# A change to a kernel

A Trainium2 kernel in Tile. Each change is traced through the code before it is run; then its result is given, and at the end why.

## The inputs

From the reference program:

~~~python
D_MODEL = 1024
BATCH = 1
SEQ = 512
DEPTH = 2
MEM_TOKENS = 256
GRID_W = 64
A_HEADS = 4
A_HEAD_DIM = D_MODEL // 8
A_WIDTH = A_HEADS * A_HEAD_DIM
A_CONV = 5
A_CHUNK = 128
B_HEADS = 8
B_HEAD_DIM = D_MODEL // 16
B_WIDTH = B_HEADS * B_HEAD_DIM
NA_ROWS = 8
NA_COLS = 16
C_HEADS = 8
C_HEAD_DIM = D_MODEL // 16
C_WIDTH = C_HEADS * 2 * C_HEAD_DIM
Q_BLOCK = 128
X_HEADS = 4
X_HEAD_DIM = D_MODEL // X_HEADS
FFN_HIDDEN = -(-8 * D_MODEL // (3 * 256)) * 256
ROPE_THETA = 10000.0
LN_EPS = 1e-5
DEEPNORM_ALPHA = (2 * DEPTH) ** 0.25
DEEPNORM_BETA = (8 * DEPTH) ** -0.25
N_EVEN = (DEPTH + 1) // 2
N_ODD = DEPTH // 2
EVEN_IN = 4 * A_WIDTH + 4 * A_HEADS + 3 * B_WIDTH
STATE_NEG = -1e30
HALF = D_MODEL // 2
HGRN_HEADS = 4
HGRN_DIM = HALF // HGRN_HEADS
HGRN_CHUNK = 64
FOX_HEADS = 8
FOX_DIM = HALF // FOX_HEADS
LRU_WIDTH = HALF
LRU_BLOCKS = 8
LRU_BLOCK_DIM = LRU_WIDTH // LRU_BLOCKS
LRU_C = 8.0
CONV_WIDTH = 4
SB_HEADS = 8
SB_DIM = HALF // SB_HEADS
EPS = 1e-5
def setup_inputs(seed=0):
    out = dict(first_inputs(seed))
    for name, value in second_inputs(seed + 1).items():
        if name != "x":
            out[name + "_2"] = value
    return out
def setup_inputs(seed=0):
    import zlib
    import numpy as np
    out = dict(_drawn_inputs(seed))
    spreads = {}
    factors = {'even_rpb': 25.489,
     'odd_lambda': 8.0,
     'odd_subln_g': 8.0,
     'ev_fox_bf_2': 64.0,
     'hgrn_lb_2': 5.585,
     'ev_hgrn_norm_g_2': 33.103,
     'od_conv_b_2': 3.782,
     'od_gate_a_b_2': 63.76,
     'od_gate_x_b_2': 22.004}
    for name, (base, spread) in spreads.items():
        noise = np.random.default_rng([zlib.crc32(name.encode()), seed]).standard_normal(out[name].shape)
        drawn = base * np.exp(spread * noise) if base else spread * noise
        out[name] = __import__('jax').numpy.asarray(drawn.astype(out[name].dtype))
    for name, factor in factors.items():
        out[name] = (out[name] * factor).astype(out[name].dtype)
    return out
~~~

## The kernel

This version passes the check below. Parts that the changes do not touch are left out, as marked.

~~~python
import math
from contextlib import ExitStack
import numpy as np
import concourse.bass as bass
from concourse import mybir
F32 = mybir.dt.float32
F32R = mybir.dt.float32r
U8 = mybir.dt.uint8
AF = mybir.ActivationFunctionType
ALU = mybir.AluOpType
AX = mybir.AxisListType
PSUM = bass.MemoryType.PSUM
P = 128
S = 512
D = 1024
KT = 8
MEM = 256
FF = 2816
FT = FF // P
DN_ALPHA = (2 * 2) ** 0.25
LN_EPS = 1e-5
LAM_INIT = 0.8 - 0.6 * math.exp(-0.3 * 1)
FPARTS = (8, 7, 7)
NEG = -1e30
LEVELS = (64, 32, 16, 8, 4, 2, 1)
def _blocks_a(w):
    k, n = w.shape
    return np.ascontiguousarray(
        w.reshape(k // P, P, n // P, P).transpose(2, 1, 0, 3)
    ).reshape(n // P, P, k)
def _blocks_b(w):
    k, n = w.shape
    nb = n // 512
    return np.ascontiguousarray(
        w.reshape(k // 256, 2, P, nb, 512).transpose(3, 0, 2, 1, 4)
    ).reshape(nb * (k // 256), P, 1024)
def _cols(v):
    return np.ascontiguousarray(v.reshape(-1, P).T)
# ... lines 39 to 67 left out
    nb = np.zeros((8, P, 3, 256), np.float32)
    for kind, (qc0, kcol) in enumerate(NA_KINDS()):
# ... lines 70 to 82 left out
        kv = f["mem_wkv"][l]
# ... lines 84 to 86 left out
    def ffn(pre, gu, dn):
        a = _blocks_a(gu)
        o[pre + "_gu"] = a
        off = 0
        for n, t in enumerate(FPARTS):
            o[f"{pre}_d{n}"] = _blocks_a(dn[off * P : (off + t) * P])
            off += t
# ... lines 94 to 96 left out
    lnp = [(f["ln_g"][l, j], f["ln_b"][l, j]) for l in range(2) for j in range(3)]
# ... lines 98 to 121 left out
    def diag_pairs(g):
        r = np.zeros((4, P, P), np.float32)
        for n in range(8):
            s = 64 * (n % 2)
            r[n // 2, s : s + 64, s : s + 64] = g[n]
        return np.ascontiguousarray(r.transpose(1, 0, 2)).reshape(P, 512)
# ... lines 128 to 136 left out
def NA_KINDS():
    edge = np.concatenate([np.arange(8), np.arange(56, 64)])
    left = np.concatenate([edge, np.arange(8, 24)])
    mid = np.arange(8, 40)
    right = np.concatenate([np.arange(40, 56), edge])
    return ((0, left), (16, mid), (48, right))
# ... lines 143 to 156 left out
    for kind, (qc0, kcol) in enumerate(NA_KINDS()):
# ... lines 158 to 172 left out
        right = (t // h) % 2
# ... lines 174 to 179 left out
class Prog:
    def __init__(self, ctx, tc, a):
        self.tc, self.nc, self.a = tc, tc.nc, a
        nc = tc.nc
        self.cp = ctx.enter_context(tc.tile_pool(name="cst", bufs=1))
        self.st = ctx.enter_context(tc.tile_pool(name="state", bufs=1))
        self.wp = ctx.enter_context(tc.tile_pool(name="wts", bufs=4))
        self.ps = ctx.enter_context(tc.tile_pool(name="ps", bufs=4, space=PSUM))
        st = self.st
        self.XF = [st.tile([P, S], F32, name=f"xf{k}") for k in range(KT)]
        self.XH = [st.tile([P, S], F32R, name=f"xh{k}") for k in range(KT)]
        self.XL = [st.tile([P, S], F32R, name=f"xl{k}") for k in range(KT)]
        self.AO = [st.tile([P, S], F32, name=f"ao{k}") for k in range(KT)]
        cp = self.cp
        def load(name, shape, src):
            t = cp.tile(shape, F32, name="k_" + name)
            nc.gpsimd.dma_start(out=t, in_=src)
            return t
# ... lines 198 to 203 left out
        self.lnp = load("lnp", [P, 160], a["lnp"])
        rt = cp.tile([P, 4 * P], F32R, name="k_r")
# ... lines 206 to 210 left out
        ones = cp.tile([P, 3 * P], F32, name="k_ones")
        nc.vector.memset(ones[:, 0:P], 1.0 / D)
        nc.vector.memset(ones[:, P : 2 * P], 1.0 / P)
        nc.vector.memset(ones[:, 2 * P : 3 * P], -1.0)
        self.ones_d, self.ones_p = ones[:, 0:P], ones[:, P : 2 * P]
        nr = cp.tile([P, P], F32R, name="k_nr")
        nc.vector.tensor_copy(nr, ones[:, 2 * P : 3 * P])
        self.mones_r = nr
        cc = cp.tile([P, 4], F32, name="k_cc")
        nc.vector.memset(cc[:, 0:1], LN_EPS)
        nc.vector.memset(cc[:, 1:2], 1.0)
        self.eps, self.one = cc[:, 0:1], cc[:, 1:2]
        self.kv = {}
    def mm(self, tag="mm"):
        return self.ps.tile([P, S], F32, name="p_" + tag, tag=tag, bufs={"mm": 2, "sc": 4, "tp": 2}[tag])
    def four(self):
        return [self.mm("mm"), self.mm("mm"), self.mm("tp"), self.mm("tp")]
    def split(self, hi, lo, src, scale=1.0):
        nc = self.nc
        nc.scalar.activation(hi, src, AF.Copy, scale=scale)
        if scale == 1.0:
            nc.vector.tensor_tensor(lo, src, hi.bitcast(F32), ALU.subtract)
        else:
            nc.vector.scalar_tensor_tensor(lo, src, scale, hi.bitcast(F32), ALU.mult, ALU.subtract)
    def mm3(self, out, w, x, start, stop):
        nc = self.nc
        (wh, wl), (xh, xl) = w, x
        nc.tensor.matmul(out, wh, xh, start=start, stop=False)
        nc.tensor.matmul(out, wh, xl, start=False, stop=False)
        nc.tensor.matmul(out, wl, xh, start=False, stop=stop)
    def fetch(self, src, n=1024):
        nc = self.nc
        raw = self.wp.tile([P, 1024], F32, name="w_raw", tag="w_raw", bufs=3)
        hi = self.wp.tile([P, 1024], F32R, name="w_hi", tag="w_hi", bufs=4)
        lo = self.wp.tile([P, 1024], F32R, name="w_lo", tag="w_lo", bufs=4)
        nc.sync.dma_start(out=raw[:, :n], in_=src)
        self.split(hi[:, :n], lo[:, :n], raw[:, :n])
        return hi, lo
    def block_a(self, w, ps, xh, xl, c0=0, c1=S, kts=None):
        n = len(xh)
        for k in range(n):
            ws = slice(k * P, (k + 1) * P)
            self.mm3(ps[:, c0:c1], (w[0][:, ws], w[1][:, ws]), (xh[k][:, c0:c1], xl[k][:, c0:c1]), k == 0, k == n - 1)
    def proj_a(self, src, evac, halves=False, tags=("mm",)):
        nb = len(src)
        if not halves:
            for n, s in enumerate(src):
                w = self.fetch(s)
                ps = self.mm(tags[n % len(tags)])
                self.block_a(w, ps, self.XH, self.XL)
                evac(n, ps, 0, S)
            return
        ws = [self.fetch(s) for s in src]
        pss = self.four()[:nb]
        for c0 in (0, 256):
            for n in range(nb):
                self.block_a(ws[n], pss[n], self.XH, self.XL, c0, c0 + 256)
                evac(n, pss[n], c0, c0 + 256)
    def proj_b(self, src, lhs, ntile, evac):
        pss = self.four()[:ntile]
        for j in range(4):
            w = self.fetch(src[j])
            for t in range(ntile):
                for i in range(2):
                    k = 2 * j + i
                    ws = slice(i * 512, (i + 1) * 512)
                    self.mm3(pss[t], lhs(k, t), (w[0][:, ws], w[1][:, ws]), k == 0, k == 7)
        for t in range(ntile):
            evac(t, pss[t])
    def x_tile(self, k, t):
        c = slice(t * P, (t + 1) * P)
        return self.XH[k][:, c], self.XL[k][:, c]
    def add_partial(self, m, ps, first):
        nc = self.nc
        if first:
            nc.vector.scalar_tensor_tensor(self.XF[m], self.XF[m], DN_ALPHA, ps, ALU.mult, ALU.add)
        else:
            nc.vector.tensor_tensor(self.XF[m], self.XF[m], ps, ALU.add)
    def close_sublayer(self, src, hs, ls, first, ln, last=False):
        nc, tc = self.nc, self.tc
        n = len(hs)
        g0 = ln * 16
        with tc.tile_pool(name="ln", bufs=2, reuse_waits="tile") as lp:
            def statistics(c, sm, sq):
                st = self.mm("tp")
                nc.tensor.matmul(st[:, 0:256], self.ones_d, sm, start=True, stop=True)
                nc.tensor.matmul(st[:, 256:512], self.ones_d, sq, start=True, stop=True)
                r = lp.tile([P, 256], F32, name="ln_r", tag="ln_r")
                mu = lp.tile([P, 256], F32, name="ln_m", tag="ln_m")
                nc.scalar.activation(r, st[:, 0:256], AF.Square)
                nc.scalar.activation(mu, st[:, 0:256], AF.Copy)
                nc.vector.tensor_tensor(r, st[:, 256:512], r, ALU.subtract)
                nc.vector.tensor_scalar(r, r, 0.0, None, ALU.max)
                nc.scalar.activation(r, r, AF.Ln, bias=self.eps)
                nc.scalar.activation(r, r, AF.Exp, scale=-0.5)
                return mu, r
            def norm(m, c, mu, r, eng):
                g, b = self.lnp[:, g0 + m : g0 + m + 1], self.lnp[:, g0 + 8 + m : g0 + 9 + m]
                t = lp.tile([P, 256], F32, name="ln_t", tag="ln_t", bufs=8)
                eng.tensor_tensor(t, self.XF[m][:, c], mu, ALU.subtract)
                nc.vector.scalar_tensor_tensor(t, t, g, r, ALU.mult, ALU.mult)
                if not last:
                    nc.scalar.activation(self.XH[m][:, c], t, AF.Identity, bias=b)
                    nc.vector.scalar_tensor_tensor(
                        self.XL[m][:, c], t, b, self.XH[m][:, c].bitcast(F32), ALU.add, ALU.subtract
                    )
                return lambda: nc.scalar.activation(self.XF[m][:, c], t, AF.Identity, bias=b)
            held, stats = {}, None
            for half in range(2):
                c = slice(half * 256, half * 256 + 256)
                order = list(range(8)) if half == 0 else list(range(7, -1, -1))
                sm = lp.tile([P, 256], F32, name="ln_s", tag="ln_s")
                sq = lp.tile([P, 256], F32, name="ln_q", tag="ln_q")
                prev = None
                for at, m in enumerate(order):
                    w = held.get(m) if half == 1 and at < 4 else None
                    if w is None:
                        w = self.fetch(src[m], n * P)
                    held[m] = w
                    ps = self.mm(("mm", "sc")[at % 2])
                    self.block_a(w, ps, hs, ls, half * 256, half * 256 + 256)
                    if first:
                        nc.vector.scalar_tensor_tensor(
                            self.XF[m][:, c], self.XF[m][:, c], DN_ALPHA, ps[:, c], ALU.mult, ALU.add
                        )
                    else:
                        nc.vector.tensor_tensor(self.XF[m][:, c], self.XF[m][:, c], ps[:, c], ALU.add)
                    x2 = lp.tile([P, 256], F32, name="ln_x2", tag="ln_x2", bufs=3)
                    nc.scalar.activation(x2, self.XF[m][:, c], AF.Square)
                    eng = nc.vector if at == 7 else nc.gpsimd
                    if at == 1:
                        eng.tensor_tensor(sm, self.XF[order[0]][:, c], self.XF[m][:, c], ALU.add)
                        eng.tensor_tensor(sq, prev, x2, ALU.add)
                    elif at > 1:
                        eng.tensor_tensor(sm, sm, self.XF[m][:, c], ALU.add)
                        eng.tensor_tensor(sq, sq, x2, ALU.add)
                    prev = x2
                    if half == 1:
                        norm(at, slice(0, 256), *stats, nc.vector)()
                stats = statistics(c, sm, sq)
            rest = [norm(m, c, *stats, nc.gpsimd if m in (2, 5) else nc.vector) for m in range(8)]
            for f in rest:
                f()
    def close_mixer(self, src, ln):
        for k in range(KT):
            self.split(self.XH[k], self.XL[k], self.AO[k])
        self.close_sublayer(src, self.XH, self.XL, True, ln)
    def ffn(self, pre, ln, last=False):
        nc, tc, a = self.nc, self.tc, self.a
        with tc.tile_pool(name="ffn", bufs=2, reuse_waits="tile") as fp:
            off = 0
            for part, nt in enumerate(FPARTS):
                hs, ls = [], []
                for t in range(nt):
                    hs.append(fp.tile([P, S], F32R, name="f_h", tag="f_h", bufs=11))
                    ls.append(fp.tile([P, S], F32R, name="f_l", tag="f_l", bufs=11))
                def evac(n, ps, c0, c1, keep={}):
                    t = n // 2
                    c = slice(c0, c1)
                    if n % 2 == 0:
                        s = fp.tile([P, S], F32, name="f_s", tag="f_s", bufs=3)
                        nc.scalar.activation(s[:, c], ps[:, c], AF.Silu)
                        keep[t, c0] = s
                    else:
                        s = keep.pop((t, c0))
                        nc.vector.tensor_tensor(s[:, c], s[:, c], ps[:, c], ALU.mult)
                        self.split(hs[t][:, c], ls[t][:, c], s[:, c])
                src = []
                for t in range(nt):
                    src += [a[pre + "_gu"][off + t], a[pre + "_gu"][FT + off + t]]
                if part == 0:
                    self.proj_a(src[:4], evac, halves=True)
                    self.proj_a(src[4:], lambda n, ps, c0, c1: evac(n + 4, ps, c0, c1), tags=("mm", "sc"))
                else:
                    self.proj_a(src, evac, tags=("mm", "sc"))
                off += nt
                d = a[f"{pre}_d{part}"]
                if part < len(FPARTS) - 1:
                    for m in range(8):
                        w = self.fetch(d[m], nt * P)
                        ps = self.mm(("mm", "sc")[m % 2])
                        self.block_a(w, ps, hs, ls)
                        self.add_partial(m, ps, part == 0)
                else:
                    self.close_sublayer([d[m] for m in range(8)], hs, ls, False, ln, last)
    def mem_kv(self, l, pool):
        nc, tc, a = self.nc, self.tc, self.a
        w = a[f"w_x{l}"]
        kh = [pool.tile([P, MEM], F32R, name=f"m_kh{m}", tag=f"m_kh{m}", bufs=1) for m in range(8)]
        kl = [pool.tile([P, MEM], F32R, name=f"m_kl{m}", tag=f"m_kl{m}", bufs=1) for m in range(8)]
        v = [pool.tile([P, D], F32, name=f"m_v{t}", tag=f"m_v{t}", bufs=1) for t in range(2)]
        with tc.tile_pool(name="mem", bufs=1, side="right") as mp:
            mh, ml = [], []
            for k in range(KT):
                r = mp.tile([P, MEM], F32, name="mm_r", tag="mm_r", bufs=3)
                nc.sync.dma_start(out=r, in_=a["memT"][k])
                mh.append(mp.tile([P, MEM], F32R, name=f"mm_h{k}"))
                ml.append(mp.tile([P, MEM], F32R, name=f"mm_l{k}"))
                self.split(mh[k], ml[k], r)
            for m in range(8):
                wb = self.fetch(w[m])
                ps = self.mm()
                self.block_a(wb, ps, mh, ml, 0, MEM)
                self.split(kh[m], kl[m], ps[:, :MEM])
            for nb in range(2):
                def evac(t, ps, nb=nb):
                    nc.vector.tensor_copy(v[t][:, nb * 512 : nb * 512 + 512], ps)
                self.proj_b(
                    w[8 + 4 * nb : 12 + 4 * nb],
                    lambda k, t: (mh[k][:, t * P : t * P + P], ml[k][:, t * P : t * P + P]),
                    2,
                    evac,
                )
        self.kv[l] = (kh, kl, v)
    def normalise(self, p, rs, n):
        nc = self.nc
        nc.vector.reciprocal(rs, rs)
        for t in range(n):
            nc.vector.tensor_scalar(p[:, t, :], p[:, t, :], rs[:, t : t + 1], None, ALU.mult)
    def cross(self, l, ln):
        nc, tc, a = self.nc, self.tc, self.a
        w = a[f"w_x{l}"]
        kh, kl, v = self.kv[l]
        with tc.tile_pool(name="xa", bufs=2, reuse_waits="tile") as xp:
            for h in range(4):
                qh = [xp.tile([P, S], F32R, name="x_qh", tag=f"x_qh{j}") for j in range(2)]
                ql = [xp.tile([P, S], F32R, name="x_ql", tag=f"x_ql{j}") for j in range(2)]
                def evac(n, ps, c0, c1):
                    self.split(qh[n][:, c0:c1], ql[n][:, c0:c1], ps[:, c0:c1], scale=1.0 / 16)
                self.proj_a([w[16 + 2 * h], w[17 + 2 * h]], evac, halves=(h == 0))
                p = xp.tile([P, 4, MEM], F32, name="x_p", tag="x_p")
                st = xp.tile([P, 8], F32, name="x_st", tag="x_st")
                for t in range(4):
                    if t % 2 == 0:
                        ps = self.mm("sc")
                    o = ps[:, (t % 2) * MEM : (t % 2) * MEM + MEM]
                    ts = slice(t * P, t * P + P)
                    for j in range(2):
                        m = 2 * h + j
                        self.mm3(o, (qh[j][:, ts], ql[j][:, ts]), (kh[m], kl[m]), j == 0, j == 1)
                    nc.vector.tensor_reduce(st[:, t : t + 1], o, AX.X, ALU.max, negate=True)
                    nc.scalar.activation(
                        p[:, t, :], o, AF.Exp, bias=st[:, t : t + 1], accum_out=st[:, 4 + t : 5 + t]
                    )
                self.normalise(p, st[:, 4:8], 4)
                pt = []
                for j in range(2):
                    ps = self.mm("tp")
                    for t in range(4):
                        nc.tensor.transpose(ps[:, t * P : t * P + P], p[:, t, j * P : j * P + P], self.ident)
                    pj = xp.tile([P, S], F32, name="x_pt", tag=f"x_pt{j}")
                    if j == 0:
                        nc.scalar.activation(pj, ps, AF.Copy)
                    else:
                        nc.vector.tensor_copy(pj, ps)
                    pt.append(pj)
                for j in range(2):
                    ps = self.mm("sc")
                    f0 = h * 256 + j * P
                    for t in range(2):
                        nc.tensor.matmul(ps, v[t][:, f0 : f0 + P], pt[t], start=t == 0, stop=t == 1)
                    if j == 0:
                        nc.scalar.activation(self.AO[2 * h + j], ps, AF.Copy)
                    else:
                        nc.vector.tensor_copy(self.AO[2 * h + j], ps)
        self.close_mixer([w[24 + m] for m in range(8)], ln)
    def load_x(self):
        nc = self.nc
        for k in range(KT):
            nc.sync.dma_start(out=self.XF[k], in_=self.a["xT"][k])
            self.split(self.XH[k], self.XL[k], self.XF[k])
    def even1(self):
        with self.tc.tile_pool(name="mlt", bufs=1, side="right") as tp:
            self.mlstm(tp)
            self.neighbour()
    def even1_close(self):
        self.close_mixer([self.a["w_e1"][29 + m] for m in range(8)], 0)
    def conv_taps(self, out, xp, w, taps, bias=None):
        nc = self.nc
        if bias is None:
            nc.vector.tensor_scalar(out, xp[:, 0:S], w[0], None, ALU.mult)
        else:
            nc.vector.tensor_scalar(out, xp[:, 0:S], w[0], bias, ALU.mult, ALU.add)
        for j in range(1, taps):
            nc.vector.scalar_tensor_tensor(out, xp[:, j : j + S], w[j], out, ALU.mult, ALU.add)
    def mlstm(self, tp):
        nc, tc, a = self.nc, self.tc, self.a
        w = a["w_e1"]
        with ExitStack() as ctx:
            mp = ctx.enter_context(tc.tile_pool(name="ml", bufs=2, reuse_waits="tile"))
            dp = ctx.enter_context(tc.tile_pool(name="mld", bufs=1, space=bass.MemoryType.DRAM))
            cw = mp.tile([P, 40], F32, name="cw", bufs=1)
            nc.gpsimd.dma_start(out=cw, in_=a["conv_w"])
            gb = mp.tile([P, 1], F32, name="gb", bufs=1)
            nc.gpsimd.dma_start(out=gb, in_=a["gate_b"])
            ocol = mp.tile([P, 164], F32, name="ocol", bufs=1)
            nc.vector.memset(ocol, 0.0)
            nc.vector.memset(ocol[:, 36:37], 1.0)
            li = tp.tile([64, S], F32, name="li", bufs=1)
            lf = mp.tile([64, S], F32, name="lf", bufs=1)
            fl = tp.tile([64, S], F32, name="fl", bufs=1)
            def first(n, ps, c0, c1):
                c = slice(c0, c1)
                if n == 0:
                    nc.scalar.activation(li[:, c], ps[0:64, c], AF.Identity, bias=gb[0:64])
                    nc.scalar.activation(lf[:, c], ps[64:128, c], AF.Identity, bias=gb[64:128])
                else:
                    nc.scalar.activation(self.AO[n - 1][:, c], ps[:, c], AF.Sigmoid)
            self.proj_a([w[0], w[9], w[10], w[11]], first, halves=True)
            self.proj_a([w[12]], lambda n, ps, c0, c1: first(4, ps, c0, c1))
            v = [mp.tile([P, S], F32, name=f"av{t}", tag=f"av{t}", bufs=1) for t in range(4)]
# ... lines 522 to 534 left out
            mmd = dp.tile([4, 2, S], F32, name="mmd")
# ... lines 536 to 540 left out
            ucol = mp.tile([P, 4, 64], F32, name="ucol", bufs=1)
# ... lines 542 to 544 left out
            for h in range(4):
                parts = []
                for n, blk in enumerate((w[1 + h], w[5 + h])):
                    xp = mp.tile([P, S + 4], F32, name="xp", tag="xp")
# ... lines 549 to 551 left out
                    ac = mp.tile([P, S], F32, name="ac", tag="ac", bufs=1)
# ... lines 553 to 555 left out
                    hi = mp.tile([P, S], F32R, name="qk_h", tag=f"qk_h{n}")
                    lo = mp.tile([P, S], F32R, name="qk_l", tag=f"qk_l{n}")
# ... lines 558 to 560 left out
                mmb = mp.tile([P, 2, S], F32, name="mmb", tag="mmb")
                nc.gpsimd.dma_start(out=mmb, in_=mmd[h : h + 1].to_broadcast([P, 2, S]))
                mmx = mp.tile([P, 2, S], F32, name="mmx", tag="mmx", bufs=1)
# ... lines 564 to 571 left out
                for i in range(4):
# ... lines 573 to 576 left out
                    e = mp.tile([P, 640], F32, name="e", tag="e")
# ... lines 578 to 584 left out
                    g = mp.tile([P, 640], F32, name="g", tag="g", bufs=5)
# ... lines 586 to 589 left out
                for d in range(2):
# ... lines 591 to 605 left out
                    ns = tp.tile([P, S], F32, name="num", tag=f"num{h}{d}", bufs=1)
# ... lines 607 to 611 left out
            rcd = dp.tile([4, 2, S], F32, name="rcd")
            nc.gpsimd.dma_start(out=rcd[:, 0, :], in_=fl[0:4])
            nc.gpsimd.dma_start(out=rcd[:, 1, :], in_=fl[32:36])
            for h in range(4):
                rb = tp.tile([P, 2, S], F32, name="rb", tag="rb", bufs=2)
# ... lines 617 to 622 left out
    def neighbour(self):
        nc, tc, a = self.nc, self.tc, self.a
        w = a["w_e1"]
        def cr(t):
            return t.rearrange("p (r c) -> p c r", r=8)
        with tc.tile_pool(name="na", bufs=2, reuse_waits="tile") as np_:
            mask = np_.tile([P, 768], F32, name="na_m", bufs=1)
            nc.gpsimd.dma_start(out=mask, in_=a["c_na"])
            qz = [[np_.tile([P, S], F32R, name=f"nq{b}{j}", bufs=1) for j in range(4)] for b in range(2)]
# ... lines 632 to 635 left out
            for pr in range(4):
                q4 = qz[pr % 2]
                def evq(_, ps, c0, c1):
                    for hh in range(2):
                        r = slice(64 * hh, 64 * hh + 64)
                        hi, lo = q4[2 * hh][r], q4[2 * hh + 1][r]
                        self.split(hi.rearrange("p (c r) -> p c r", r=8), lo.rearrange("p (c r) -> p c r", r=8), cr(ps[r]), scale=0.125)
                self.proj_a([w[13 + pr]], evq)
                kh = np_.tile([P, 640], F32R, name="nkh", tag="nkh")
                kl = np_.tile([P, 640], F32R, name="nkl", tag="nkl")
                def key_order(ps):
                    g = cr(ps)
                    return (
                        (slice(0, 64), g[:, 0:8]),
                        (slice(64, 128), g[:, 56:64]),
                        (slice(128, 512), g[:, 8:56]),
                    )
                def evk(_, ps, c0, c1):
                    for dst, src in key_order(ps):
                        self.split(
                            kh[:, dst].rearrange("p (c r) -> p c r", r=8),
                            kl[:, dst].rearrange("p (c r) -> p c r", r=8),
                            src,
                        )
                    nc.vector.tensor_copy(kh[:, 512:640], kh[:, 0:128])
                    nc.vector.tensor_copy(kl[:, 512:640], kl[:, 0:128])
                self.proj_a([w[17 + pr]], evk)
                vt = np_.tile([P, S], F32, name="nvt", tag="nvt", bufs=1)
                v = np_.tile([P, 4, P], F32, name="nv", tag="nv")
                def evv(_, ps, c0, c1):
                    for dst, src in key_order(ps):
                        nc.scalar.activation(vt[:, dst].rearrange("p (c r) -> p c r", r=8), src, AF.Copy)
                    tp = self.mm("tp")
                    for t in range(4):
                        nc.tensor.transpose(tp[:, t * P : t * P + P], vt[:, t * P : t * P + P], self.ident)
                    nc.vector.tensor_copy(v.rearrange("p t f -> p (t f)"), tp)
                self.proj_a([w[21 + pr]], evv)
                tabs = []
                for hh in range(2):
                    h = 2 * pr + hh
                    bias = np_.tile([P, 768], F32, name="na_b", tag="na_b")
                    nc.gpsimd.dma_start(out=bias, in_=a["na_bias"][h])
                    nc.gpsimd.tensor_tensor(bias, bias, mask, ALU.add)
                    p = np_.tile([P, 4, 256], F32, name="na_p", tag="na_p")
                    st = np_.tile([P, 8], F32, name="na_st", tag="na_st")
# ... lines 681 to 705 left out
                    ta = np_.tile([P, S], F32, name="na_ta", tag="na_ta")
                    tb = np_.tile([P, S], F32, name="na_tb", tag="na_tb")
# ... lines 708 to 720 left out
    def zero_padded(self, pool, name):
        nc = self.nc
        sets = []
        for b in range(2):
            ts = [pool.tile([P, S], F32R, name=f"{name}{b}{j}", bufs=1) for j in range(4)]
            for j in range(4):
                r = slice(64, 128) if j < 2 else slice(0, 64)
                nc.vector.tensor_scalar(ts[j][r], self.XF[0][r], 0.0, None, ALU.mult)
            sets.append(ts)
        return sets
    def rms_rows(self, pool, o, g, out, gate=None):
        nc = self.nc
        x2 = pool.tile([P, S], F32, name="rms_x", tag="rms_x", bufs=1)
        nc.scalar.activation(x2, o, AF.Square)
        ps = self.mm("tp")
        nc.tensor.matmul(ps, self.ones_p, x2, start=True, stop=True)
        nc.scalar.activation(x2, ps, AF.Ln, bias=self.eps)
        nc.scalar.activation(x2, x2, AF.Exp, scale=-0.5)
        nc.vector.scalar_tensor_tensor(out, o, g, x2, ALU.mult, ALU.mult)
        if gate is not None:
            nc.vector.tensor_tensor(out, out, gate, ALU.mult)
    def odd1(self):
        nc, tc, a = self.nc, self.tc, self.a
        w = a["w_o1"]
        with tc.tile_pool(name="da", bufs=2, reuse_waits="tile") as dp:
            rope = dp.tile([P, 2 * S], F32, name="rope", bufs=1)
            nc.gpsimd.dma_start(out=rope, in_=a["c_rope"])
            cos, sin = rope[:, 0:S], rope[:, S : 2 * S]
            lp = dp.tile([P, 4, 64], F32, name="lp", bufs=1)
            nc.gpsimd.dma_start(out=lp.rearrange("p a b -> p (a b)"), in_=a["lam_p"].to_broadcast([P, 256]))
            g = dp.tile([P, 1], F32, name="sg", bufs=1)
            nc.gpsimd.dma_start(out=g, in_=a["subln"])
            nc.vector.tensor_scalar(g, g, 1.0 - LAM_INIT, None, ALU.mult)
            ls = dp.tile([P, 4], F32, name="ls", bufs=1)
            for j in range(2):
                nc.vector.tensor_tensor_reduce(
                    lp[:, 2 * j], lp[:, 2 * j], lp[:, 2 * j + 1], 1.0, 0.0, ALU.mult, ALU.add, ls[:, j : j + 1]
                )
            nc.scalar.activation(ls[:, 2:4], ls[:, 0:2], AF.Exp)
            wt = dp.tile([P, 4, 2], F32, name="wt", bufs=1)
            nc.vector.memset(wt, 1.0)
            nc.vector.tensor_tensor(ls[:, 0:1], ls[:, 3:4], ls[:, 2:3], ALU.subtract)
            nc.vector.tensor_scalar(
                wt[:, :, 1:2], wt[:, :, 1:2], -LAM_INIT, ls[:, 0:1], ALU.mult, ALU.add
            )
            v = [dp.tile([P, D], F32, name=f"dv{t}", bufs=1) for t in range(4)]
            qz = self.zero_padded(dp, "dq")
            for nb in range(2):
                def evac(t, ps, nb=nb):
                    nc.scalar.activation(v[t][:, nb * 512 : nb * 512 + 512], ps, AF.Copy)
                self.proj_b(w[16 + 4 * nb : 20 + 4 * nb], self.x_tile, 4, evac)
            def rotate(_, ps, c0, c1):
                t = dp.tile([P, S], F32, name="r_t", tag="r_t")
                nc.scalar.activation(t, ps, AF.Copy)
                sw = dp.tile([P, S], F32, name="r_s", tag="r_s")
                for n in range(4):
                    r, r2 = slice(32 * n, 32 * n + 32), slice(32 * (n ^ 1), 32 * (n ^ 1) + 32)
                    nc.gpsimd.dma_start(out=sw[r], in_=t[r2])
                y = dp.tile([P, S], F32, name="r_y", tag="r_y")
                nc.vector.tensor_tensor(y, t, cos, ALU.mult)
                nc.gpsimd.tensor_tensor(sw, sw, sin, ALU.mult)
                nc.vector.tensor_tensor(y, y, sw, ALU.add)
                self.rot = y
            for h in range(8):
# ... lines 785 to 790 left out
                kh = dp.tile([P, S], F32R, name="dkh", tag="dkh")
                kl = dp.tile([P, S], F32R, name="dkl", tag="dkl")
                self.split(kh, kl, self.rot)
                pt = dp.tile([P, 4, S], F32, name="d_pt", tag="d_pt")
                for t in range(4):
                    ts = slice(t * P, t * P + P)
                    st = dp.tile([P, 6], F32, name="d_st", tag="d_st", bufs=4)
                    pc = []
                    for c in range(2):
# ... lines 800 to 802 left out
                        p = dp.tile([P, S], F32, name="d_p", tag="d_p", bufs=4)
# ... lines 804 to 820 left out
                self.rms_rows(dp, po, g, self.AO[h])
    def odd1_close(self):
        self.close_mixer([self.a["w_o1"][24 + m] for m in range(8)], 3)
    def even2(self):
        self.hgrn()
        self.fox()
    def even2_close(self):
        self.close_mixer([self.a["w_e2"][29 + m] for m in range(8)], 6)
    def hgrn(self):
        nc, tc, a = self.nc, self.tc, self.a
        w = a["w_e2"]
        with tc.tile_pool(name="hg", bufs=2, reuse_waits="tile") as hp:
            lv = hp.tile([P, len(LEVELS), P], U8, name="lv", bufs=1)
            lvf = hp.tile([P, len(LEVELS) * P], F32, name="lvf", bufs=1)
            nc.gpsimd.dma_start(out=lvf, in_=a["c_lv"])
            nc.vector.tensor_copy(lv.rearrange("p n t -> p (n t)"), lvf)
            rs = hp.tile([P, S], F32, name="rs", bufs=1)
            nc.gpsimd.dma_start(out=rs, in_=a["c_rs"])
            g = hp.tile([P, 1], F32, name="hgg", bufs=1)
            nc.gpsimd.dma_start(out=g, in_=a["hg_g"])
            lw = hp.tile([P, 4, 3], F32, name="lw", bufs=1)
            nc.gpsimd.dma_start(out=lw.rearrange("p h r -> p (h r)"), in_=a["lb_w"])
            lm = hp.tile([P, 4, 4], F32, name="lm", bufs=1)
# ... lines 844 to 851 left out
            ks = [hp.tile([P, S], F32, name=f"hk{h}", bufs=1) for h in range(4)]
            bs = [hp.tile([P, S], F32, name=f"hb{h}", bufs=1) for h in range(4)]
            qs = [hp.tile([P, S], F32, name=f"hq{h}", bufs=1) for h in range(4)]
            def evf(h, ps, c0, c1):
                c = slice(c0, c1)
                nc.scalar.activation(bs[h][:, c], ps[:, c], AF.Sigmoid)
                nc.scalar.activation(ks[h][:, c], ps[:, c], AF.Sigmoid, scale=-1.0)
# ... lines 859 to 864 left out
            v = [hp.tile([P, S], F32, name=f"hv{t}", bufs=1) for t in range(4)]
# ... lines 866 to 868 left out
            )
            def halves(t, h):
                x = t.rearrange("p (n s h) -> p n s h", s=2, h=h)
                return x[:, :, 0], x[:, :, 1]
            def factors(b, q, k, h):
                n = S // (2 * h)
                bl, br = halves(b, h)
                d = hp.tile([P, S], F32, name="h_d", tag="h_d")
                x = hp.tile([P, S], F32, name="h_x", tag="h_x", bufs=3)
# ... lines 878 to 890 left out
            for h in range(4):
                q, k, b = qs[h], ks[h], bs[h]
                sc = hp.tile([P, 4, 640], F32, name="h_sc", tag="h_sc")
                diag = sc[:, :, 0:P]
                def square(x, y):
                    ps = self.mm("sc")
                    for c in range(4):
                        cs = slice(c * P, c * P + P)
                        nc.tensor.matmul(ps[:, cs], x[:, cs], y[:, cs], start=True, stop=True)
                    return ps.rearrange("p (c t) -> p c t", c=4)
# ... lines 901 to 925 left out
                t = hp.tile([P, S], F32, name="h_o", tag="h_o", bufs=1)
                self.rms_rows(hp, po, g, t)
                nc.vector.tensor_tensor(self.AO[h], self.AO[h], t, ALU.mult)
    def neg_log_sigmoid(self, t, tmp):
        nc = self.nc
        nc.scalar.activation(tmp, t, AF.Abs)
        nc.scalar.activation(tmp, tmp, AF.Exp, scale=-1.0)
        nc.scalar.activation(tmp, tmp, AF.Ln, bias=self.one[0 : t.shape[0]])
        nc.vector.tensor_scalar(t, t, 0.0, None, ALU.min)
        nc.vector.tensor_tensor(t, tmp, t, ALU.subtract)
    def fox(self):
        nc, tc, a = self.nc, self.tc, self.a
        w = a["w_e2"]
        with ExitStack() as ctx:
            fp = ctx.enter_context(tc.tile_pool(name="fx", bufs=2, reuse_waits="tile"))
            dp = ctx.enter_context(tc.tile_pool(name="fxd", bufs=1, space=bass.MemoryType.DRAM))
            fb = fp.tile([P, 1], F32, name="fb", bufs=1)
            nc.gpsimd.dma_start(out=fb, in_=a["fox_b"])
            z = fp.tile([32, S], F32, name="fz", bufs=1)
            zt = fp.tile([32, S], F32, name="fzt", bufs=1)
# ... lines 946 to 948 left out
            cd = dp.tile([8, S], F32, name="fcd")
            nc.gpsimd.dma_start(out=cd, in_=zt[0:8])
            v = [fp.tile([P, S], F32, name=f"fv{t}", bufs=1) for t in range(4)]
            self.proj_b(w[25:29], self.x_tile, 4, lambda t, ps: nc.vector.tensor_copy(v[t], ps))
            qz = self.zero_padded(fp, "fq")
            for pr in range(4):
                q4 = qz[pr % 2]
                def evq(_, ps, c0, c1):
                    for hh in range(2):
                        r = slice(64 * hh, 64 * hh + 64)
                        self.split(q4[2 * hh][r], q4[2 * hh + 1][r], ps[r], scale=0.125)
                self.proj_a([w[12 + pr]], evq)
                kh = fp.tile([P, S], F32R, name="fkh", tag="fkh")
                kl = fp.tile([P, S], F32R, name="fkl", tag="fkl")
                self.proj_a([w[16 + pr]], lambda n, ps, c0, c1: self.split(kh, kl, ps))
                pts = []
                for hh in range(2):
                    h = 2 * pr + hh
                    cb = fp.tile([P, S], F32, name="f_cb", tag="f_cb")
                    nc.gpsimd.dma_start(out=cb, in_=cd[h : h + 1].to_broadcast([P, S]))
                    st = fp.tile([P, 8], F32, name="f_st", tag="f_st")
                    pp = []
                    for t in range(4):
# ... lines 972 to 975 left out
                        p = fp.tile([P, n], F32, name=f"f_p{t}", tag=f"f_p{t}")
# ... lines 977 to 984 left out
                    pt = fp.tile([P, 1280], F32, name="f_pt", tag="f_pt")
# ... lines 986 to 1004 left out
    def odd2(self):
        self.lru()
        self.stick()
    def odd2_close(self):
        self.close_mixer([self.a["w_o2"][20 + m] for m in range(8)], 8)
    def lru(self):
        nc, tc, a = self.nc, self.tc, self.a
        w = a["w_o2"]
        with tc.tile_pool(name="lr", bufs=2, reuse_waits="tile") as lp:
            wg = lp.tile([P, 1024], F32, name="wg", bufs=1)
            nc.gpsimd.dma_start(out=wg, in_=a["lru_w"])
            vec = lp.tile([P, 32], F32, name="vec", bufs=1)
            nc.gpsimd.dma_start(out=vec, in_=a["lru_v"])
            lam = vec[:, 28:32]
            sp = lp.tile([P, 8], F32, name="sp", bufs=1)
# ... lines 1020 to 1027 left out
            for n in range(4):
                xp = lp.tile([P, S + 4], F32, name=f"lxp{n}", bufs=1)
# ... lines 1030 to 1041 left out
            for n in range(4):
                xc = lp.tile([P, S], F32, name=f"lxc{n}", bufs=1)
                self.conv_taps(xc, xps[n], [vec[:, 4 * n + j : 4 * n + j + 1] for j in range(4)], 4, vec[:, 16 + n : 17 + n])
                xcs.append(xc)
                for k, dst in enumerate((rr, ii)):
                    ps = self.mm("sc")
                    nc.tensor.matmul(ps, wg[:, (4 * k + n) * P : (4 * k + n + 1) * P], xc, start=True, stop=True)
                    t = lp.tile([P, S], F32, name=f"lri{k}{n}", bufs=1)
                    nc.scalar.activation(t, ps, AF.Sigmoid, bias=vec[:, 20 + 4 * k + n : 21 + 4 * k + n])
                    dst.append(t)
            for n in range(4):
# ... lines 1053 to 1056 left out
                a2 = lp.tile([P, S], F32, name="la2", tag="la2")
# ... lines 1058 to 1065 left out
    def stick(self):
        nc, tc, a = self.nc, self.tc, self.a
        w = a["w_o2"]
        with tc.tile_pool(name="sb", bufs=2, reuse_waits="tile") as sp_:
            v = [sp_.tile([P, S], F32, name=f"sv{t}", bufs=1) for t in range(4)]
            self.proj_b(w[16:20], self.x_tile, 4, lambda t, ps: nc.vector.tensor_copy(v[t], ps))
            qz = self.zero_padded(sp_, "sq")
            for pr in range(4):
                q4 = qz[pr % 2]
                def evq(_, ps, c0, c1):
                    for hh in range(2):
                        r = slice(64 * hh, 64 * hh + 64)
                        self.split(q4[2 * hh][r], q4[2 * hh + 1][r], ps[r], scale=0.125)
                self.proj_a([w[8 + pr]], evq)
                kh = sp_.tile([P, S], F32R, name="skh", tag="skh")
                kl = sp_.tile([P, S], F32R, name="skl", tag="skl")
                self.proj_a([w[12 + pr]], lambda n, ps, c0, c1: self.split(kh, kl, ps))
                ws = []
                for hh in range(2):
                    parts = {}
                    ws.append({})
                    for i in (3, 2, 1, 0):
# ... lines 1088 to 1091 left out
                        t = sp_.tile([P, n], F32, name="s_t", tag="s_t", padded_shape=[P, S])
                        zs = sp_.tile([P, n], F32, name=f"s_z{i}", tag=f"s_z{i}", bufs=3)
# ... lines 1094 to 1100 left out
                        hi = sp_.tile([P, n], F32R, name=f"s_h{i}", tag=f"s_h{i}")
                        lo = sp_.tile([P, n], F32R, name=f"s_l{i}", tag=f"s_l{i}")
# ... lines 1103 to 1121 left out
def place_tables(nc):
    from concourse import hw_specs
    sets = [(n, fs) for n, (_, fs) in enumerate(hw_specs.get_activation_tables("trn2").items())]
    for b in nc.cur_f.blocks:
        acts = [i for i in b.instructions if isinstance(i, mybir.InstActivation)]
        at, now, out = 0, None, []
        for i in b.instructions:
            if isinstance(i, mybir.InstActivation):
                if now is None or i.func not in now[1]:
# ... lines 1131 to 1136 left out
                    now = left[0]
                    out.append(
                        mybir.InstLoadActFuncSet(
                            name=nc.get_next_instruction_name(), engine=i.engine, act_func_set_id=now[0], ins=[], outs=[]
                        )
                    )
                at += 1
            out.append(i)
        if acts:
            b.instructions = out
def program(ctx, tc, a):
    p = Prog(ctx, tc, a)
    p.load_x()
    for l in range(2):
        (p.even1, p.odd1)[l]()
        with tc.tile_pool(name=f"kv{l}", bufs=1, side="right") as kp:
            (p.even1_close, p.odd1_close)[l]()
            p.mem_kv(l, kp)
            p.cross(l, 3 * l + 1)
        p.ffn(f"f{l}", 3 * l + 2)
    for l in range(2):
        (p.even2, p.odd2)[l]()
        (p.even2_close, p.odd2_close)[l]()
        p.ffn(f"f{l + 2}", 7 + 2 * l, last=l == 1)
    for k in range(KT):
        tc.nc.sync.dma_start(out=a["out"][k], in_=p.XF[k])
def kernel(**inputs):
    import concourse.bacc as bacc
    import concourse.tile as tile
    from concourse.bass_utils import run_bass_kernel_spmd
    nc = bacc.Bacc("TRN2", target_bir_lowering=False, num_devices=1)
    arrays, args = {}, {}
    for name, v in layout(inputs).items():
        arrays["in_" + name] = v
        args[name] = nc.dram_tensor("in_" + name, v.shape, mybir.dt.from_np(v.dtype), kind="ExternalInput").ap()
    args["out"] = nc.dram_tensor("out_x", (KT, P, S), F32, kind="ExternalOutput").ap()
# ... lines 1173 to 1179 left out
~~~

## The check

Each version is built for the chip and then run in the instruction-level simulator with its race detector on. The run must end, and the outputs must be finite and agree with the reference within bounds. A version can fail by a data race, a semaphore race, a deadlock, NaN or inf, wrong values, a read of memory that it has not written, or a refusal by the build. The simulator fills memory that was never written with NaN and refuses most reads of bytes that still belong to an earlier tile. Tile gives a tile its slot at its first write; tiles of one tag take their slots in the order in which the code first writes them, while other ready work may be reordered; a deadlock over slots is found when the kernel is built. The race detector takes semaphore waits and drains, with what follows from them, as order. Queue order serves between TensorE's matmuls and transposes, except in the row-tile case below; on another engine it does not order a compute instruction's write after an earlier compute instruction's read, whatever the distance. It also counts as data races, when nothing orders them, two engines on one PSUM bank and 32-partition quadrant, reads included; two matmuls from different row tiles of one tiling mode into one bank and quadrant; and two Pool instructions in which different Q7 cores both read or both write the same 16 partitions, the cores being counted from each operand's start partition. A wait on an engine's compute instruction covers its earlier compute instructions. Most reads of SBUF or PSUM bytes last written under another tensor's name are refused, padding included.

## Change 1, to the kernel above

~~~diff
--- before.py
+++ after.py
@@ -221,6 +221,7 @@
         nc.vector.memset(cc[:, 1:2], 1.0)
         self.eps, self.one = cc[:, 0:1], cc[:, 1:2]
         self.kv = {}
+        self.pending = []
     def mm(self, tag="mm"):
         return self.ps.tile([P, S], F32, name="p_" + tag, tag=tag, bufs={"mm": 2, "sc": 4, "tp": 2}[tag])
     def four(self):
@@ -263,20 +264,32 @@
         ws = [self.fetch(s) for s in src]
         pss = self.four()[:nb]
         for c0 in (0, 256):
+            if c0:
+                self.settle()
             for n in range(nb):
                 self.block_a(ws[n], pss[n], self.XH, self.XL, c0, c0 + 256)
                 evac(n, pss[n], c0, c0 + 256)
-    def proj_b(self, src, lhs, ntile, evac):
+    def settle(self):
+        for f in self.pending:
+            f()
+        self.pending = []
+    def proj_b(self, src, lhs, ntile, evac, halves=False):
         pss = self.four()[:ntile]
-        for j in range(4):
-            w = self.fetch(src[j])
-            for t in range(ntile):
-                for i in range(2):
-                    k = 2 * j + i
-                    ws = slice(i * 512, (i + 1) * 512)
-                    self.mm3(pss[t], lhs(k, t), (w[0][:, ws], w[1][:, ws]), k == 0, k == 7)
-        for t in range(ntile):
-            evac(t, pss[t])
+        ws = {}
+        for ts in (range(0, 2), range(2, ntile)) if halves else (range(ntile),):
+            if halves and ts[0] > 0:
+                self.settle()
+            for j in range(4):
+                if j not in ws:
+                    ws[j] = self.fetch(src[j])
+                w = ws[j]
+                for t in ts:
+                    for i in range(2):
+                        k = 2 * j + i
+                        c = slice(i * 512, (i + 1) * 512)
+                        self.mm3(pss[t], lhs(k, t), (w[0][:, c], w[1][:, c]), k == 0, k == 7)
+            for t in ts:
+                evac(t, pss[t])
     def x_tile(self, k, t):
         c = slice(t * P, (t + 1) * P)
         return self.XH[k][:, c], self.XL[k][:, c]
@@ -290,67 +303,82 @@
         nc, tc = self.nc, self.tc
         n = len(hs)
         g0 = ln * 16
-        with tc.tile_pool(name="ln", bufs=2, reuse_waits="tile") as lp:
-            def statistics(c, sm, sq):
-                st = self.mm("tp")
-                nc.tensor.matmul(st[:, 0:256], self.ones_d, sm, start=True, stop=True)
-                nc.tensor.matmul(st[:, 256:512], self.ones_d, sq, start=True, stop=True)
-                r = lp.tile([P, 256], F32, name="ln_r", tag="ln_r")
-                mu = lp.tile([P, 256], F32, name="ln_m", tag="ln_m")
-                nc.scalar.activation(r, st[:, 0:256], AF.Square)
-                nc.scalar.activation(mu, st[:, 0:256], AF.Copy)
-                nc.vector.tensor_tensor(r, st[:, 256:512], r, ALU.subtract)
-                nc.vector.tensor_scalar(r, r, 0.0, None, ALU.max)
-                nc.scalar.activation(r, r, AF.Ln, bias=self.eps)
-                nc.scalar.activation(r, r, AF.Exp, scale=-0.5)
-                return mu, r
-            def norm(m, c, mu, r, eng):
-                g, b = self.lnp[:, g0 + m : g0 + m + 1], self.lnp[:, g0 + 8 + m : g0 + 9 + m]
-                t = lp.tile([P, 256], F32, name="ln_t", tag="ln_t", bufs=8)
-                eng.tensor_tensor(t, self.XF[m][:, c], mu, ALU.subtract)
-                nc.vector.scalar_tensor_tensor(t, t, g, r, ALU.mult, ALU.mult)
-                if not last:
-                    nc.scalar.activation(self.XH[m][:, c], t, AF.Identity, bias=b)
+        turn = dict.fromkeys("sqxrmt", 0)
+        def room(kind):
+            first, count = {"s": (0, 2), "q": (2, 2), "x": (4, 3), "r": (7, 2), "m": (9, 2), "t": (11, 5)}[kind]
+            at = first + turn[kind] % count
+            turn[kind] += 1
+            return self.AO[at // 2][:, at % 2 * 256 : at % 2 * 256 + 256]
+        def statistics(c, sm, sq):
+            st = self.mm("tp")
+            nc.tensor.matmul(st[:, 0:256], self.ones_d, sm, start=True, stop=True)
+            nc.tensor.matmul(st[:, 256:512], self.ones_d, sq, start=True, stop=True)
+            r = room("r")
+            mu = room("m")
+            nc.scalar.activation(r, st[:, 0:256], AF.Square)
+            nc.scalar.activation(mu, st[:, 0:256], AF.Copy)
+            nc.vector.tensor_tensor(r, st[:, 256:512], r, ALU.subtract)
+            nc.vector.tensor_scalar(r, r, 0.0, None, ALU.max)
+            nc.scalar.activation(r, r, AF.Ln, bias=self.eps)
+            nc.scalar.activation(r, r, AF.Exp, scale=-0.5)
+            return mu, r
+        def norm(m, c, mu, r, eng, eng2=None):
+            g, b = self.lnp[:, g0 + m : g0 + m + 1], self.lnp[:, g0 + 8 + m : g0 + 9 + m]
+            t = room("t")
+            eng.tensor_tensor(t, self.XF[m][:, c], mu, ALU.subtract)
+            nc.vector.scalar_tensor_tensor(t, t, g, r, ALU.mult, ALU.mult)
+            xh, xl, xf = (x[m][:, c] for x in (self.XH, self.XL, self.XF))
+            def whole():
+                nc.scalar.activation(xf, t, AF.Identity, bias=b)
+            if last:
+                return whole
+            nc.scalar.activation(xh, t, AF.Identity, bias=b)
+            if eng2 is None:
+                nc.vector.scalar_tensor_tensor(xl, t, b, xh.bitcast(F32), ALU.add, ALU.subtract)
+                return whole
+            whole()
+            eng2.tensor_tensor(xl, xf, xh.bitcast(F32), ALU.subtract)
+            return lambda: None
+        held, stats = {}, None
+        for half in range(2):
+            c = slice(half * 256, half * 256 + 256)
+            order = list(range(8)) if half == 0 else list(range(7, -1, -1))
+            sm = room("s")
+            sq = room("q")
+            prev = None
+            for at, m in enumerate(order):
+                w = held.get(m) if half == 1 and at < 4 else None
+                if w is None:
+                    w = self.fetch(src[m], n * P)
+                held[m] = w
+                ps = self.mm(("mm", "sc")[at % 2])
+                self.block_a(w, ps, hs, ls, half * 256, half * 256 + 256)
+                if first:
                     nc.vector.scalar_tensor_tensor(
-                        self.XL[m][:, c], t, b, self.XH[m][:, c].bitcast(F32), ALU.add, ALU.subtract
+                        self.XF[m][:, c], self.XF[m][:, c], DN_ALPHA, ps[:, c], ALU.mult, ALU.add
                     )
-                return lambda: nc.scalar.activation(self.XF[m][:, c], t, AF.Identity, bias=b)
-            held, stats = {}, None
-            for half in range(2):
-                c = slice(half * 256, half * 256 + 256)
-                order = list(range(8)) if half == 0 else list(range(7, -1, -1))
-                sm = lp.tile([P, 256], F32, name="ln_s", tag="ln_s")
-                sq = lp.tile([P, 256], F32, name="ln_q", tag="ln_q")
-                prev = None
-                for at, m in enumerate(order):
-                    w = held.get(m) if half == 1 and at < 4 else None
-                    if w is None:
-                        w = self.fetch(src[m], n * P)
-                    held[m] = w
-                    ps = self.mm(("mm", "sc")[at % 2])
-                    self.block_a(w, ps, hs, ls, half * 256, half * 256 + 256)
-                    if first:
-                        nc.vector.scalar_tensor_tensor(
-                            self.XF[m][:, c], self.XF[m][:, c], DN_ALPHA, ps[:, c], ALU.mult, ALU.add
-                        )
-                    else:
-                        nc.vector.tensor_tensor(self.XF[m][:, c], self.XF[m][:, c], ps[:, c], ALU.add)
-                    x2 = lp.tile([P, 256], F32, name="ln_x2", tag="ln_x2", bufs=3)
-                    nc.scalar.activation(x2, self.XF[m][:, c], AF.Square)
-                    eng = nc.vector if at == 7 else nc.gpsimd
-                    if at == 1:
-                        eng.tensor_tensor(sm, self.XF[order[0]][:, c], self.XF[m][:, c], ALU.add)
-                        eng.tensor_tensor(sq, prev, x2, ALU.add)
-                    elif at > 1:
-                        eng.tensor_tensor(sm, sm, self.XF[m][:, c], ALU.add)
-                        eng.tensor_tensor(sq, sq, x2, ALU.add)
-                    prev = x2
-                    if half == 1:
-                        norm(at, slice(0, 256), *stats, nc.vector)()
-                stats = statistics(c, sm, sq)
-            rest = [norm(m, c, *stats, nc.gpsimd if m in (2, 5) else nc.vector) for m in range(8)]
-            for f in rest:
-                f()
+                else:
+                    nc.vector.tensor_tensor(self.XF[m][:, c], self.XF[m][:, c], ps[:, c], ALU.add)
+                x2 = room("x")
+                nc.scalar.activation(x2, self.XF[m][:, c], AF.Square)
+                eng = nc.vector if at == 7 else nc.gpsimd
+                if at == 1:
+                    eng.tensor_tensor(sm, self.XF[order[0]][:, c], self.XF[m][:, c], ALU.add)
+                    eng.tensor_tensor(sq, prev, x2, ALU.add)
+                elif at > 1:
+                    eng.tensor_tensor(sm, sm, self.XF[m][:, c], ALU.add)
+                    eng.tensor_tensor(sq, sq, x2, ALU.add)
+                prev = x2
+                if half == 1:
+                    norm(at, slice(0, 256), *stats, nc.vector)()
+            stats = statistics(c, sm, sq)
+        def finish():
+            for m in range(8):
+                norm(m, c, *stats, (nc.vector, nc.gpsimd)[m % 2], (None, nc.gpsimd)[m % 2])()
+        if last:
+            finish()
+        else:
+            self.pending.append(finish)
     def close_mixer(self, src, ln):
         for k in range(KT):
             self.split(self.XH[k], self.XL[k], self.AO[k])
@@ -768,7 +796,7 @@
             for nb in range(2):
                 def evac(t, ps, nb=nb):
                     nc.scalar.activation(v[t][:, nb * 512 : nb * 512 + 512], ps, AF.Copy)
-                self.proj_b(w[16 + 4 * nb : 20 + 4 * nb], self.x_tile, 4, evac)
+                self.proj_b(w[16 + 4 * nb : 20 + 4 * nb], self.x_tile, 4, evac, halves=nb == 0)
             def rotate(_, ps, c0, c1):
                 t = dp.tile([P, S], F32, name="r_t", tag="r_t")
                 nc.scalar.activation(t, ps, AF.Copy)
~~~

### Trace

1. Hunks in order.
 - `__init__`: adds the Python list `self.pending`.
 - `proj_a`: with `halves`, calls `self.settle()` between the column trips 0 and 256.
 - `settle`/`proj_b`: `settle` runs and empties the list. `proj_b` gains `halves`, which splits tiles t into (0,1) and (2,3) and keeps fetched weights in `ws`.
 - `close_sublayer`: the pool "ln" goes. Its scratch becomes half-tiles of `self.AO` through `room`. The last eight norms become `finish`, deferred unless `last`; odd m there use Pool, also for `XL`.
 - `odd1`: `halves=nb == 0`.

2. `room` by hand, with slot = `first + turn % count`, tile slot//2 and column half slot%2. s: 0,1 (AO[0]). q: 2,3 (AO[1]). x: 4,5,6 (AO[2], left of AO[3]). r: 7,8 (right of AO[3], left of AO[4]). m: 9,10 (right of AO[4], left of AO[5]). t: 11 to 15 (right of AO[5], AO[6], AO[7]). The ranges are disjoint and end at 15, the last half of AO[7]. Each is [P, 256] F32, the shape of the removed tiles, so the uses fit.

3. Does a scratch slot overwrite AO data still needed? `close_mixer` emits all eight splits of `self.AO[k]` before calling `close_sublayer`, so the first write to AO comes later in program order, and Tile tracks that write-after-read through the tile's access history. In `ffn` AO holds nothing: the mixer's or cross's values were already consumed by the previous `close_mixer`. No live value is lost here.

4. Slot reuse inside one call. x has three slots: x2 at trip 3 reuses slot 4, last read by the Pool add at trip 1 (as `prev`, then as `x2`), three trips back as with `bufs=3`. t has five in place of eight: norm 5 reuses slot 11. Its earlier readers are the in-place Vector op, the `XH` activation, the `XL` op (when `eng2` is None) and `whole`. All are emitted before norm 5, since `whole` is now called at once rather than in a later loop. With the old order, eight norms then eight `whole` calls, slots still to be read would have been overwritten; here every call in `finish` is `norm(...)()`. The slots are regions of one permanent tile, so no slot wait exists to form a cycle; only backward dependencies remain.

5. Closure values in `finish`. After the half loop `c` is slice(256, 512) and `stats` is the second pair: r in slot 8, mu in slot 10. The second statistics' PE, ACT and Vector work is emitted before the deferral, so `finish` needs no PSUM and no weight slot. `turn`, `g0` and `norm` are locals of that call, retained by the closure. It uses no pool tile of "ffn" or of the kv pool, so the closing of either does not touch it.

6. Who may write AO[4] or AO[5] between close and settle? After `even1_close` and `odd1_close` comes `mem_kv`, which writes kh, kl, v and mem tiles, and reads `memT`, not XH. Then `cross`: h=0 runs `proj_a(..., halves=(h == 0))`. Trip c0=0 reads XH columns 0:256, already normed in half 1's loop; `settle` follows; trip c0=256 then reads the finished columns. AO is written only at the end of the head. Closed by `if c0: self.settle()`.

7. After `cross` comes `ffn`: part 0 begins with `self.proj_a(src[:4], evac, halves=True)`, so the settle precedes every read of columns 256:512, and it precedes `add_partial` on XF. `evac` writes "ffn" tiles. The same entry serves f2 and f3.

8. After f0 comes `odd1`. Does anything read XH or XF early? `zero_padded` reads `self.XF[0][r]` times 0.0 before the settle. The right half is then the unnormalised sum, but finite, so zero results. `proj_b` with nb=0: the first group is t=0,1, and `x_tile` gives columns 0:128 and 128:256, both done. Then `ts[0] > 0` for range(2, 4) settles, and t=2,3 read 256:512. nb=1 runs after. AO[h] is first written by `rms_rows`, much later.

9. Slots in that `proj_b`. Four fetches live across both groups: w_hi and w_lo have `bufs=4`, w_raw has 3 and is released after its split. The second group fetches nothing, so four fit. PSUM takes `four()`, two mm and two tp, evacuated at each group's end; `settle` takes none. Each pss[t] still sees k=0 first with start and k=7 last with stop. `ws` merely keeps Python references, as `held` keeps eight in a four-slot tag; slot release follows accessors. With `halves` False the loop reduces to the former one.

10. After f1 comes `even2` (`hgrn`), after f2 comes `odd2` (`lru`). Their first projections lie in left-out lines (859-864, 1030-1041). What prints: `evf` takes c0, c1 and slices by them, the shape of a halves evacuation. If an evacuation there wrote AO at c0=0, before the settle, `hgrn` visibly keeps its four heads in AO[0] to AO[3], while the live r and mu are in AO[4] and AO[5]. For `lru` nothing decides it on the page.

11. Last sublayer: `if last: finish()` runs immediately, `norm` returns `whole` without touching XH, and XF is complete before the output DMA. `pending` is empty because `ffn` settled at its part 0.

12. New Pool write: `eng2.tensor_tensor(xl, xf, xh.bitcast(F32), ALU.subtract)`. All operands are in SBUF, with 128 partitions from 0; the Trainium skill's GPSIMD page bars only PSUM and lists tensor_tensor among what the cores run. The output is F32R, formerly written here by Vector; the Trainium skill does not say that Pool may not write it. Order: xh by ACT, xf by `whole()` on ACT, then Pool reads both, all tracked. xf is overwritten after the subtract that produced t had read it. The value is (t+b) minus its rounded part, equal to Vector's form up to rounding.

13. Races on Pool: the operations all start at partition 0, so each Q7 core keeps its own 16 partitions, and successive Pool operations touch no foreign core's share. Pool's and Vector's shared SBUF port costs time, not order. For PSUM, `st` is read by ACT then Vector; that code is unchanged and Tile orders same-bank pairs.

14. ACT tables: `finish` adds only Identity, which the Trainium skill's ScalarE page places among the cheap fillers of every set (it names copy, identity and the like). The deferral mixes it among Sigmoid, Silu or Exp without a missing entry. Net SBUF falls by the "ln" pool, so space cannot tighten.

15. Weighing: no printed line yields a fault. The riskiest access is the deferred read of r and mu in AO[4] and AO[5] together with the late write of XH and XL columns 256:512; it is closed by `if c0: self.settle()` and, in `odd1`, by `if halves and ts[0] > 0:`. Residual risk lies in the unseen first projections of `hgrn` and `lru` (stale columns would give wrong values) and in Pool's F32R output. The forecast is a pass.

Verdict before the run: it passes the check (chance of passing: 84 in 100).

### Result

The version passed the check.

## Why change 1 passed

A near version was refused by the build:

~~~text
ValueError: Not enough space for pool "ffn" with 50 kb per partition, max_allocated=0 in MemoryType.SB. There was 48.6875 kb per partition left
  Pool allocated at kernel.py:380
  line 1195, in kernel: with tile.TileContext(nc) as tc, ExitStack() as ctx:
~~~

From that version to this one (the hunks that bear on the fault; 2 others are left out):

~~~diff
--- before.py
+++ after.py
@@ -298,12 +304,16 @@
         n = len(hs)
         g0 = ln * 16
-        scope = ExitStack()
-        lp = scope.enter_context(tc.tile_pool(name="ln", bufs=2, side="right", reuse_waits="tile"))
+        turn = dict.fromkeys("sqxrmt", 0)
+        def room(kind):
+            first, count = {"s": (0, 2), "q": (2, 2), "x": (4, 3), "r": (7, 2), "m": (9, 2), "t": (11, 5)}[kind]
+            at = first + turn[kind] % count
+            turn[kind] += 1
+            return self.AO[at // 2][:, at % 2 * 256 : at % 2 * 256 + 256]
         def statistics(c, sm, sq):
             st = self.mm("tp")
             nc.tensor.matmul(st[:, 0:256], self.ones_d, sm, start=True, stop=True)
             nc.tensor.matmul(st[:, 256:512], self.ones_d, sq, start=True, stop=True)
-            r = lp.tile([P, 256], F32, name="ln_r", tag="ln_r")
-            mu = lp.tile([P, 256], F32, name="ln_m", tag="ln_m")
+            r = room("r")
+            mu = room("m")
             nc.scalar.activation(r, st[:, 0:256], AF.Square)
             nc.scalar.activation(mu, st[:, 0:256], AF.Copy)
@@ -315,5 +325,5 @@
         def norm(m, c, mu, r, eng, eng2=None):
             g, b = self.lnp[:, g0 + m : g0 + m + 1], self.lnp[:, g0 + 8 + m : g0 + 9 + m]
-            t = lp.tile([P, 256], F32, name="ln_t", tag="ln_t", bufs=8)
+            t = room("t")
             eng.tensor_tensor(t, self.XF[m][:, c], mu, ALU.subtract)
             nc.vector.scalar_tensor_tensor(t, t, g, r, ALU.mult, ALU.mult)
@@ -334,6 +344,6 @@
             c = slice(half * 256, half * 256 + 256)
             order = list(range(8)) if half == 0 else list(range(7, -1, -1))
-            sm = lp.tile([P, 256], F32, name="ln_s", tag="ln_s")
-            sq = lp.tile([P, 256], F32, name="ln_q", tag="ln_q")
+            sm = room("s")
+            sq = room("q")
             prev = None
             for at, m in enumerate(order):
@@ -350,5 +360,5 @@
                 else:
                     nc.vector.tensor_tensor(self.XF[m][:, c], self.XF[m][:, c], ps[:, c], ALU.add)
-                x2 = lp.tile([P, 256], F32, name="ln_x2", tag="ln_x2", bufs=3)
+                x2 = room("x")
                 nc.scalar.activation(x2, self.XF[m][:, c], AF.Square)
                 eng = nc.vector if at == 7 else nc.gpsimd
@@ -364,8 +374,6 @@
             stats = statistics(c, sm, sq)
         def finish():
-            rest = [norm(m, c, *stats, (nc.vector, nc.gpsimd)[m % 2], (None, nc.gpsimd)[m % 2]) for m in range(8)]
-            for f in rest:
-                f()
-            scope.close()
+            for m in range(8):
+                norm(m, c, *stats, (nc.vector, nc.gpsimd)[m % 2], (None, nc.gpsimd)[m % 2])()
         if last:
             finish()
@@ -1170,10 +1178,8 @@
     for l in range(2):
         (p.even1, p.odd1)[l]()
-        kv = ExitStack()
-        kp = kv.enter_context(tc.tile_pool(name=f"kv{l}", bufs=1, side="right"))
-        (p.even1_close, p.odd1_close)[l]()
-        p.mem_kv(l, kp)
-        p.cross(l, 3 * l + 1)
-        p.pending.append(kv.close)
+        with tc.tile_pool(name=f"kv{l}", bufs=1, side="right") as kp:
+            (p.even1_close, p.odd1_close)[l]()
+            p.mem_kv(l, kp)
+            p.cross(l, 3 * l + 1)
         p.ffn(f"f{l}", 3 * l + 2)
     for l in range(2):
~~~

The change defers `finish` past the end of `close_sublayer`, so its scratch must outlive the call; here it does so without keeping a further pool open. The line that keeps this right is `return self.AO[at // 2][:, at % 2 * 256 : at % 2 * 256 + 256]`: the scratch lies in permanent tiles that are idle then, and `with tc.tile_pool(name=f"kv{l}", bufs=1, side="right") as kp:` closes before `p.ffn`.

The near version kept a pool "ln" open until `scope.close()` inside `finish`, and the kv pool until the `kv.close` queued by `p.pending.append(kv.close)` ran. Both wait for `settle`, which `ffn` reaches only after opening its own pool.

That pool needs 22 + 22 + 6 = 50 KiB; the message gives 48.6875 left, 1.3125 short. By the printed shapes "ln" holds 19 KiB (2+2+2+2+3+8) and kv 24 KiB (8+8+8). The refused `ffn` is likely the one after `cross`, where both are held; the message does not say which. Releasing "ln" would leave 67.6875 (not run).

The rule, a pool must fit beside the pools still open, comes from the message. With five `t` slots `finish` must also call each norm's result at once, as `norm(...)()` does; the near version's `rest` list would have overwritten `t` (not run).

On a chip. No chip run of this version is shown, and a pass in the simulator leaves that open.

The trace in hindsight. The forecast was right. Step 5 decided it, "It uses no pool tile", with step 14 on space; neither added up the pools open at `ffn`.
False: step 4, "norm 5 reuses slot 11", offered for `finish`: the `t` count runs on from 8 there, so norm 0 takes slot 14 and norm 5 reuses 14; slot 11 holds only in the half-1 loop. Step 4 also has slot 4 read "as `prev`, then as `x2`": the trip 0 tile is read once, as `prev`. Its "regions of one permanent tile" is false too: the slots lie in the eight tiles of `self.AO`.
Step 10 rested on left-out lines of `hgrn` and `lru`, step 14 on the left-out part of `place_tables`. The pass settles, for the check, the first projections there and Pool's F32R output of step 12.

To carry over. When work is deferred past the end of a function, list each pool its closure keeps open and add those bytes to the next pool opened before the deferred call runs. If its scratch moves into a shorter ring, check that each slot's last reader is emitted before the slot is taken again.
